# A change to a kernel

A Trainium2 kernel in Tile. Each change is traced through the code before it is run; then its result is given, and at the end why.

## The inputs

From the reference program:

~~~python
D_MODEL = 1024
BATCH = 1
SEQ = 256
DEPTH = 2
HEAD_DIM = 64
BLOCK = 128
ROPE_THETA = 10000.0
EPS = 1e-6
A_HEADS = 8
IDX_HEADS = 4
IDX_DIM = 64
TOPK_MAX = 256
B_Q_HEADS = 8
B_KV_HEADS = 2
WINDOW = 128
C_HEADS = 8
A_WIDTH = A_HEADS * HEAD_DIM
B_WIDTH = B_Q_HEADS * HEAD_DIM
B_KV_WIDTH = B_KV_HEADS * HEAD_DIM
C_WIDTH = C_HEADS * HEAD_DIM
SPLIT_SIZES = (
    A_WIDTH, A_WIDTH, A_WIDTH, A_WIDTH,
    IDX_HEADS * IDX_DIM, IDX_DIM, IDX_HEADS,
    B_WIDTH, B_KV_WIDTH, B_KV_WIDTH, B_WIDTH,
    C_WIDTH, C_WIDTH, C_WIDTH, C_WIDTH,
    D_MODEL, D_MODEL, D_MODEL,
)
D_IN = int(sum(SPLIT_SIZES))
SPLIT_OFFSETS = [int(o) for o in np.cumsum(SPLIT_SIZES)[:-1]]
CTX_LEN = 256
GRID_W = 64
N_MIXERS = 4
GROUP_W = D_MODEL // N_MIXERS
D_MIX = GROUP_W * N_MIXERS
HG_DK = 64
HG_DV = 64
HG_HEADS = GROUP_W // HG_DV
HG_CHUNK = 64
GA_HEADS = GROUP_W // HEAD_DIM
GA_KV = GA_HEADS // 2
DF_V = 64
DF_QK = DF_V // 2
DF_HEADS = GROUP_W // DF_V
WN_KV = WN_HEADS // 2
def setup_inputs(seed=0):
    out = dict(first_inputs(seed))
    for name, value in second_inputs(seed + 1).items():
        if name != "x":
            out[name + "_2"] = value
    return out
def setup_inputs(seed=0):
    import zlib
    import numpy as np
    out = dict(_drawn_inputs(seed))
    spreads = {}
    factors = {'norm_g': 8.0,
     'b_ada': 7.13,
     'sinks': 8.0,
     'w_br_a': 3.265,
     'w_br_b': 3.764,
     'final_g': 2.832,
     'ctx_2': 4.631,
     'b_ada_2': 8.0,
     'hg_lb_logits_2': 8.0,
     'hg_norm_g_2': 45.002,
     'ga_q_norm_g_2': 8.0,
     'ga_k_norm_g_2': 22.012,
     'df_lambda_2': 8.0,
     'df_subln_g_2': 64.0,
     'wn_sink_2': 64.0}
    for name, (base, spread) in spreads.items():
        noise = np.random.default_rng([zlib.crc32(name.encode()), seed]).standard_normal(out[name].shape)
        drawn = base * np.exp(spread * noise) if base else spread * noise
        out[name] = __import__('jax').numpy.asarray(drawn.astype(out[name].dtype))
    for name, factor in factors.items():
        out[name] = (out[name] * factor).astype(out[name].dtype)
    return out
~~~

## The kernel

This version passes the check below. Parts that the changes do not touch are left out, as marked.

~~~python
import math
from collections import deque
from contextlib import ExitStack
import concourse.bass as bass
import concourse.tile as tile
from concourse import mybir
F32 = mybir.dt.float32
F32R = mybir.dt.float32r
BF = mybir.dt.bfloat16
U8 = mybir.dt.uint8
AF = mybir.ActivationFunctionType
OP = mybir.AluOpType
AX = mybir.AxisListType
NEG = -1.0e30
FILL = -3.0e38
TAKEN = -3.3e38
TAKEN_TH = -3.2e38
EPS = 1e-6
LN_EPS = 1e-5
ALPHA = 4.0 ** 0.25
OFF1 = dict(aq=0, ak=512, av=1024, ag=1536, idx=2048, bq=2372, bkv=2884, bg=3140,
            cq=3652, ck=4164, cv=4676, cg=5188, ma=5700, mb=6724, mc=7748)
def _ap(t, base, dims):
    return bass.AP(tensor=t.tensor, offset=base.offset,
                   ap=[[base.ap[0][0], base.ap[0][1]]] + [list(d) for d in dims])
def _flat(t):
    n = len(t.shape)
    ax = "abcd"[:n - 1]
    return t.rearrange("p " + " ".join(ax) + " -> p (" + " ".join(ax) + ")")
_CF = (("sel4", (128,)), ("cs1", (2, 2, 64)), ("cfill", (128,)), ("ctri", (128,)), ("cs64", (2, 2, 64)),
       ("cs32", (2, 2, 32)), ("dmask", (4,)))
_CB = (("identb", (128,), BF), ("bandm", (3, 128), BF), ("gmask", (5, 32), U8), ("gmask32", (128,), U8),
       ("gmask64", (128,), U8))
class Halves:
    def __init__(self, ts):
        self.ts = ts
    def __getitem__(self, i):
        _, k = i[:2]
        if isinstance(k, int):
            return self.ts[k // 4][(i[0], k % 4) + tuple(i[2:])]
        h = k.start // 4
        return self.ts[h][(i[0], slice(k.start - 4 * h, k.stop - 4 * h)) + tuple(i[2:])]
    def parts(self):
        return [(t, slice(4 * h, 4 * h + 4)) for h, t in enumerate(self.ts)]
def _parts(t):
    return t.parts() if isinstance(t, Halves) else [(t, slice(0, 8))]
class Net:
    BUFS = {"th": 3, "pe": 3, "ro": 3, "rstd": 1, "score": 1, "adas": 1}
    def __init__(self, ctx, tc, I, out, dbg=None):
        self.tc, self.nc, self.I, self.out = tc, tc.nc, I, out
        self.dbg = dbg or (lambda *a: None)
        pool = lambda name, bufs, **k: ctx.enter_context(tc.tile_pool(name=name, bufs=bufs, **k))
        self.const = pool("const", 1)
        self.keep = pool("keep", 1)
# ... lines 55 to 63 left out
        self.py = pool("py", 1, space=ps)
        self.bg = deque()
        self.due = self.rate = 0.0
        self.spare = None
        self.nspare = 0
    def K(self, name, shape, dt=F32, tag=None):
        return self.keep.tile(shape, dt, name=name, tag=tag or name)
    def W(self, name, shape, dt=F32, tag=None):
        tag = tag or name
        return self.wk.tile(shape, dt, name=name, tag=tag, bufs=self.BUFS.get(tag))
    def P(self, pool, shape, dt=F32):
        return pool.tile(shape, dt, name="ps")
    def halves(self, name):
        return Halves([self.K(name + t, [128, 4, 256], tag=t) for t in ("t3a", "t3b")])
    def pair(self, name, tags):
        return tuple(self.K(name + s, [128, 8, 256], F32R, tag=t) for s, t in zip("hl", tags))
    def mm(self, o, l, r, start=True, stop=True):
        self.nc.tensor.matmul(o, l, r, start=start, stop=stop, skip_group_check=True)
    def T(self, o, i):
        n = i.shape[0]
        self.nc.tensor.transpose(o, i, self.ident[:n, :n])
    def split(self, h, l, x, eng="s"):
        if eng == "s":
            self.nc.scalar.activation(h, x, AF.Copy)
        else:
            self.nc.vector.tensor_copy(h, x)
        self.nc.vector.tensor_tensor(l, x, h, op=OP.subtract)
    def load_consts(self):
        nc, I, C = self.nc, self.I, self.const
        pc = self.W("pc", [24, 128], tag="rstd")
        nc.sync.dma_start(out=pc[0:8], in_=I["c"].rearrange("b (k p) -> (b k) p", p=128))
        nc.sync.dma_start(out=pc[8:16], in_=I["c_2"].rearrange("b (k p) -> (b k) p", p=128))
        nc.sync.dma_start(out=pc[16:24], in_=I["c_ctx_2"].rearrange("(k p) -> k p", p=128))
        self.ident = C.tile([128, 128], F32, name="ident")
        nc.sync.dma_start(out=self.ident, in_=I["ident"])
        colC = C.tile([128, 24], F32, name="colC")
        self.cs = C.tile([128, 8, 32], F32, name="cs")
        nc.vector.memset(self.cs, 0.0)
        p = self.P(self.tr, [128, 512])
        self.T(p[:, :24], pc)
        nc.vector.tensor_copy(colC, p[:, :24])
        th = C.tile([128, 24], F32, name="cth")
        nc.scalar.activation(th, colC, AF.Tanh, scale=0.5)
        for j in range(3):
            o = 8 * j
            nc.vector.scalar_tensor_tensor(self.cs[:, :, j], th[:, o:o + 8], 1.0, colC[:, o:o + 8],
                                           op0=OP.add, op1=OP.mult)
    def load_cols(self):
        nc, I, C = self.nc, self.I, self.const
        self.xin = self.K("xin", [128, 2, 1024], tag="t2")
        nc.sync.dma_start(out=self.xin, in_=I["x"].rearrange("b (t p) d -> p (b t) d", p=128))
        pb = self.W("pb", [96, 128], tag="rstd")
        nc.sync.dma_start(out=pb[0:48], in_=I["b_ada"].rearrange("l (k p) -> (l k) p", p=128))
        nc.sync.dma_start(out=pb[48:96], in_=I["b_ada_2"].rearrange("l (k p) -> (l k) p", p=128))
        pa = self.W("score", [68, 128])
        nc.sync.dma_start(out=pa[0:8], in_=I["final_g"].rearrange("(k p) -> k p", p=128))
        for r, n in ((8, "norm_g"), (24, "ln_g_2"), (40, "ln_b_2")):
            nc.sync.dma_start(out=pa[r:r + 16], in_=I[n].rearrange("l (k p) -> (l k) p", p=128))
        for r, n in ((56, "hg_norm_g_2"), (58, "df_subln_g_2")):
            for s in range(2):
                nc.sync.dma_start(out=pa[r:r + 2, 64 * s:64 * s + 64], in_=I[n])
        nc.sync.dma_start(out=pa[60:68], in_=I["hg_lb_logits_2"].rearrange("l d (k p) -> (l d k) p", p=128))
        self.colA = C.tile([128, 68], F32, name="colA")
        self.colB = C.tile([128, 96], F32, name="colB")
        for src, dst in ((pb, self.colB), (pa, self.colA)):
            n = src.shape[0]
            p = self.P(self.tr, [128, 512])
            self.T(p[:, :n], src)
            nc.vector.tensor_copy(dst, p[:, :n])
    def more_consts(self):
        nc, I, C, V = self.nc, self.I, self.const, self.nc.vector
        cf = C.tile([128, sum(math.prod(n) for _, n in _CF)], F32, name="cf")
        nc.sync.dma_start(out=cf, in_=I["cf"])
        cb = self.K("cb", [128, sum(math.prod(n) for _, n, _ in _CB)], tag="at")
        nc.sync.dma_start(out=cb, in_=I["cb"])
# ... lines 139 to 147 left out
        for name, shape, dt in _CB:
            n = math.prod(shape)
            t = C.tile([128, n], dt, name="c_" + name)
# ... lines 151 to 155 left out
        def bc(name, n, src, t=None):
            t = t if t is not None else C.tile([128, n], F32, name="b_" + name)
            nc.sync.dma_start(out=t, in_=bass.AP(tensor=src.tensor, offset=src.offset, ap=[[0, 128], [1, n]]))
            return t
        self.sink1 = bc("sinks", 16, I["sinks"])
        self.sink2 = bc("wn_sink_2", 8, I["wn_sink_2"])
        self.gq = bc("gaq", 128, I["ga_q_norm_g_2"])
        self.gk = bc("gak", 128, I["ga_k_norm_g_2"])
        dfl = bc("dfl", 256, I["df_lambda_2"], self.K("dfl", [128, 256], tag="b2"))
        self.ones = C.tile([128, 32], F32, name="ones")
        V.memset(self.ones, 1.0)
        self.nones = C.tile([128, 128], F32, name="nones")
        V.memset(self.nones, -1.0)
        self.eps = C.tile([128, 2], F32, name="eps")
        V.memset(self.eps[:, 0:1], EPS)
        V.memset(self.eps[:, 1:2], LN_EPS)
        self.mhalf = C.tile([128, 8], F32, name="mhalf")
        V.memset(self.mhalf, -0.5)
        self.nsink1 = C.tile([128, 16], F32, name="nsink1")
        V.tensor_scalar(self.nsink1, self.sink1, -1.0, None, op0=OP.mult)
        self.nsink2 = C.tile([128, 8], F32, name="nsink2")
        V.tensor_scalar(self.nsink2, self.sink2, -1.0, None, op0=OP.mult)
        d = dfl.rearrange("p (l a b d) -> p (l a) b d", l=2, a=2, b=2)
        pr = self.W("rstd", [128, 4, 32])
        V.tensor_tensor(pr, d[:, :, 0], d[:, :, 1], op=OP.mult)
        sm = C.tile([128, 4], F32, name="lamsm")
        V.tensor_reduce(sm, pr, axis=AX.X, op=OP.add)
        nc.scalar.activation(sm, sm, AF.Exp)
        self.nlam = C.tile([128, 2], F32, name="nlam")
        self.lam_init = [0.8 - 0.6 * math.exp(-0.3 * l) for l in range(2)]
# ... lines 186 to 191 left out
        m = C.tile([128, 4], F32, name="lbm")
        V.tensor_tensor(m, lb[:, 0], lb[:, 1], op=OP.max)
        e = C.tile([128, 2, 4], F32, name="lbe")
# ... lines 195 to 199 left out
        lbs = C.tile([128, 2, 4], F32, name="lbs")
# ... lines 201 to 203 left out
        self.fB = C.tile([128, 2, 4], F32, name="fB")
        self.fA = C.tile([128, 2, 4], F32, name="fA")
        V.tensor_scalar(self.fB, lbs, -0.5, 0.5, op0=OP.mult, op1=OP.add)
        V.tensor_tensor(self.fA, self.fB, lbs, op=OP.add)
    def raw(self, ap, k0, c0, n, spare=False):
        if spare and self.spare:
            w = self.K("wsp", [128, 4, 256], tag=self.spare[self.nspare % len(self.spare)])
            self.nspare += 1
        else:
            w = self.wr.tile([128, 4, 256], F32, name="wr", tag="wr")
        self.nc.sync.dma_start(out=w[:, :, :n], in_=ap[k0 * 128:k0 * 128 + 512, c0:c0 + n].rearrange(
            "(k p) n -> p k n", p=128))
        return w
    def wtile(self, ap, c0, n=256, kt=8):
        hs, ls = [], []
        for k in range(0, kt, 4):
            r = self.raw(ap, k, c0, n)
            h = self.wh.tile([128, 4, 256], F32R, name="wh", tag="wh")
            l = self.wl.tile([128, 4, 256], F32R, name="wl", tag="wl")
            self.split(h[:, :, :n], l[:, :, :n], r[:, :, :n])
            hs.append(h)
            ls.append(l)
        return tuple(lambda k, c=slice(0, n), t=t: t[k // 4][:, k % 4, c] for t in (hs, ls))
    def after_tile(self):
        self.due += self.rate
        while self.due >= 1 and self.bg:
            self.due -= 1
            self.bg.popleft()()
    def proj_tok(self, w, n, u):
        p = self.P(self.pj, [128, 2, 256])
        for t in range(2):
            ts = slice(t * 128, t * 128 + 128)
            for k in range(8):
                for i, (a, b) in enumerate(((0, 0), (1, 0), (0, 1))):
                    self.mm(p[:, t, :n], u[a][:, k, ts], w[b](k), start=k == 0 and i == 0,
                            stop=k == 7 and i == 2)
        return p
    def proj_ch(self, w, u, kt=8):
        p = self.P(self.pj, [128, 2, 256])
        for j in range(2):
            cs = slice(j * 128, j * 128 + 128)
            for k in range(kt):
                for i, (a, b) in enumerate(((0, 0), (1, 0), (0, 1))):
                    self.mm(p[:, j, :], w[b](k, cs), u[a][:, k, :], start=k == 0 and i == 0,
                            stop=k == kt - 1 and i == 2)
        return p
    def to_channels(self, src, dst):
        for k in range(0, 8, 2):
            p = self.P(self.tr, [128, 2, 256])
            for j in range(2):
                for t in range(2):
                    self.T(p[:, j, 128 * t:128 * t + 128], src[:, t, (k + j) * 128:(k + j) * 128 + 128])
            self.nc.scalar.activation(dst[:, k:k + 2], p, AF.Copy)
    def ada(self, l, blk):
        nc = self.nc
        nv = 1 if blk == 1 else 2
        wa = self.I["w_ada" if blk == 1 else "w_ada_2"][l]
        v0 = blk - 1
        mod = self.const.tile([128, 24, nv], F32, name=f"mod{blk}{l}")
        def job(n):
            bias = self.colB[:, 48 * (blk - 1) + 24 * l:48 * (blk - 1) + 24 * l + 24]
            p = self.P(self.pj, [128, 512])
            for k in range(8):
                if k % 4 == 0:
                    w = self.raw(wa, k, n * 256, 256, True)
                g = 32 * (k % 4)
                self.mm(p[g:g + 32, :256], self.cs[:, k, :], w[:, k % 4, :], start=k < 4, stop=k >= 4)
            sb = self.W("adas", [128, 256])
            nc.scalar.activation(sb, p[:, :256], AF.Copy)
            pc = self.P(self.tr, [128, 2, 4, 32])
            for j in range(2):
                self.T(pc[:, j].rearrange("p g v -> p (g v)"), sb[:, 128 * j:128 * j + 128])
            r = self.W("adar", [128, 2, nv])
            nc.vector.tensor_reduce(r, pc[:, :, :, v0:v0 + nv].rearrange("p j g v -> p j v g"), axis=AX.X, op=OP.add)
            nc.vector.scalar_tensor_tensor(mod[:, 2 * n:2 * n + 2, :], r, 0.5,
                                           bias[:, 2 * n:2 * n + 2][:, :, None].to_broadcast([128, 2, nv]),
                                           op0=OP.mult, op1=OP.add)
        return mod, [lambda n=n: job(n) for n in range(12)]
    def chan_sum(self, x, square=False):
        p = self.P(self.lg, [128, 512])
        for k in range(8):
            if square and k % 2 == 0:
                q = self.W("th", [128, 2, 256])
                self.nc.scalar.activation(q, x[:, k:k + 2], AF.Square)
            g = 32 * (k % 4)
            self.mm(p[g:g + 32, :256], self.ones, q[:, k % 2] if square else x[:, k], start=k < 4, stop=k >= 4)
        sb = self.W("th", [128, 256])
        self.nc.scalar.activation(sb, p[:, :256], AF.Copy)
        p = self.P(self.lg, [128, 512])
        self.mm(p[:, :256], self.sel4, sb)
        return p[:, :256]
    def rstd_row(self, s, eps):
        nc = self.nc
        r = self.W("rstd", [128, 256])
        nc.scalar.preload_act_table_set("natural_log_exp_and_others")
        nc.scalar.activation(r, s, AF.Ln, scale=1.0 / 1024, bias=self.eps[:, eps:eps + 1])
        nc.scalar.activation(r, r, AF.Exp, scale=-0.5)
        return r
    def rstd_small(self, r, ss):
        self.nc.vector.tensor_scalar(r, ss, 1.0 / 64, EPS, op0=OP.mult, op1=OP.add)
        self.nc.gpsimd.tensor_tensor(r, r, self.mhalf[:, :r.shape[1]], op=OP.pow)
    def rope(self, dst, src, H, cs, D=64, axial=False, dup=False):
        V = self.nc.vector
        n = H * D
        src = src[:, :, :n]
        q = D // 4 if axial else D // 2
        t2 = self.W("rt2", [128, 2, 256])
        hd = lambda a: a.rearrange("p t (h d) -> p t h d", h=H)
        t1 = hd(t2[:, :, n:2 * n]) if dup else dst
        V.tensor_tensor(t1, hd(src), cs[:, :, 0][:, :, None, :].to_broadcast([128, 2, H, D]), op=OP.mult)
        t2 = t2[:, :, :n]
        if axial or H == 2:
            nb = 2 if axial else 1
            sw = lambda a, t: a[:, t].rearrange("p (h b a d) -> p h b a d", h=H, b=nb, a=2)
            for t in range(2):
                V.tensor_tensor(sw(t2, t), sw(src, t)[:, :, :, ::-1],
                                cs[:, t, 1].rearrange("p (b a d) -> p b a d", b=nb, a=2)[:, None]
                                .to_broadcast([128, H, nb, 2, q]), op=OP.mult)
        else:
            sw = lambda a: a.rearrange("p t (h a d) -> p t h a d", h=H, a=2)
            V.tensor_tensor(sw(t2), sw(src)[:, :, :, ::-1],
                            cs[:, :, 1].rearrange("p t (a d) -> p t a d", a=2)[:, :, None]
                            .to_broadcast([128, 2, H, 2, q]), op=OP.mult)
        b = hd(t2)
        if dup:
            a, b = (v[:, :, :, None].to_broadcast([128, 2, H, 2, D]) for v in (t1, b))
            for t in range(2):
                V.tensor_tensor(dst[:, t], a[:, t], b[:, t], op=OP.add)
        else:
            V.tensor_tensor(dst, t1, b, op=OP.add)
    def tok_to_ch(self, dst, src, scale=1.0, n=2):
        p = self.P(self.tr, [128, 2, 2, 128])
        for j in range(n):
            for t in range(2):
                self.T(p[:, j, t], src[:, t, 128 * j:128 * j + 128])
        self.nc.scalar.activation(dst, p[:, :n].rearrange("p j t n -> p j (t n)"), AF.Copy, scale=scale)
# ... lines 340 to 344 left out
        sl = slice(hs[0], hs[-1] + 1, hs[1] - hs[0] if nh > 1 else 1)
# ... lines 346 to 353 left out
    def p_times_v(self, e, hs, L, y, v):
        nst = L // 128
        p = self.P(self.tr, [128, 4, 128])
        ef = e.rearrange("p h (s c) -> p (h s) c", c=128)
        nb = ef.shape[1]
        for b in range(nb):
            self.T(p[:, b, :], ef[:, b, :])
        pt = self.W("pt", [128, 4, 128])
        self.nc.scalar.activation(pt[:, :nb], p[:, :nb], AF.Copy)
        for j, h in enumerate(hs):
            for s in range(nst):
                self.mm(y[:, h, :], pt[:, j * nst + s, :], v(h, s), start=s == 0, stop=s == nst - 1)
    def softmax_scale(self, nm, ss, H, sink=None):
        nc = self.nc
        if sink is not None:
            es = self.W("es", [128, 8])[:, :H]
            nc.vector.tensor_tensor(es, nm, sink, op=OP.add)
            nc.scalar.activation(es, es, AF.Exp)
            nc.vector.tensor_tensor(ss, ss, es, op=OP.add)
        r = self.W("rec", [128, 8])[:, :H]
        nc.vector.reciprocal(r, ss)
        return r
    def y_scale(self, y, r, H, tag=None):
        ysb = self.K("ys", [128, H, 64], tag=tag) if tag else self.W("ysb", [128, H, 64])
        self.nc.vector.tensor_tensor(ysb, y, r[:, :, None].to_broadcast([128, H, 64]), op=OP.mult)
        return ysb
    def stat(self, name):
        return self.W(name, [128, 8])
    def gate_silu(self, dst, p):
        nc = self.nc
        th = self.W("th", [128, 2, 256])
        nc.scalar.activation(th, p, AF.Tanh, scale=0.5)
        nc.vector.scalar_tensor_tensor(dst, th, 1.0, p, op0=OP.add, op1=OP.mult)
    def affine_split(self, h, l, x, scale, bias, r=None):
        V = self.nc.vector
        for k in range(8):
            t = self.W("af", [128, 256])
            if r is None:
                V.tensor_scalar(t, x[:, k], scale[:, k:k + 1], None, op0=OP.mult)
            else:
                V.scalar_tensor_tensor(t, x[:, k], scale[:, k:k + 1], r, op0=OP.mult, op1=OP.mult)
            self.nc.scalar.activation(h[:, k], t, AF.Identity, bias=bias[:, k:k + 1])
            V.scalar_tensor_tensor(l[:, k], t, bias[:, k:k + 1], h[:, k], op0=OP.add, op1=OP.subtract)
    def block1(self, l, xT, mod):
        nc, V, A = self.nc, self.nc.vector, self.nc.scalar
        wi = self.I["w_in"][l]
        r = self.rstd_row(self.chan_sum(xT, True), 0)
        g1 = self.W("g1", [128, 8])
        V.scalar_tensor_tensor(g1, mod[:, 8:16, 0], 1.0, self.colA[:, 8 + 8 * l:16 + 8 * l], op0=OP.add, op1=OP.mult)
        u = self.pair("u", ("uh", "ul"))
        self.affine_split(u[0], u[1], xT, g1, mod[:, 0:8, 0], r)
        def tiles(nm, n):
            for i in range(n):
                yield i, self.wtile(wi, OFF1[nm] + 256 * i)
                self.after_tile()
        f2 = lambda t: t.rearrange("p t h d -> p t (h d)")
        iqT = self.K("iqT", [128, 3, 256], tag="s3")
        iws = self.K("iws", [128, 2, 4])
        w = self.wtile(wi, OFF1["idx"])
        ro = self.W("ro", [128, 2, 4, 64])
        self.rope(ro, self.proj_tok(w, 256, u), 4, self.cs1)
        self.tok_to_ch(iqT[:, 0:2], f2(ro))
        w = self.wtile(wi, OFF1["idx"] + 256, 68)
        p = self.proj_tok(w, 68, u)
        A.activation(iws, p[:, :, 64:68], AF.Copy, scale=1.0 / 16)
        ro = self.W("ro", [128, 2, 4, 64])
        self.rope(ro[:, :, 0:2].rearrange("p t (h a) d -> p t h a d", h=1), p, 1, self.cs1, dup=True)
        self.tok_to_ch(iqT[:, 2:3], f2(ro), n=1)
        madd = []
        for t in range(2):
            L = 128 * (t + 1)
            S = self.W("score", [128, 256])[:, :L]
# ... lines 426 to 457 left out
        Y = {m: tuple(self.K("y" + m + s, [128, 4, 256], F32R, tag=t) for s, t in zip("hl", tg))
             for m, tg in (("a", ("a1", "a2")), ("c", ("a4", "a5")), ("b", ("a7", "a3")))}
        def gate(m):
            for i, w in tiles(m + "g", 2):
                self.gate_silu(gT[m][:, 2 * i:2 * i + 2], self.proj_ch(w, u))
# ... lines 463 to 522 left out
    def finish1(self, ys, gT, Y):
        for t in range(2):
            p = self.P(self.tr, [128, 4, 128])
            src = ys[t].rearrange("p h d -> p (h d)")
            for j in range(4):
                self.T(p[:, j, :], src[:, 128 * j:128 * j + 128])
            ts = slice(t * 128, t * 128 + 128)
            y = self.W("th", [128, 4, 128])
            self.nc.vector.tensor_tensor(y, p, gT[:, :, ts], op=OP.mult)
            self.split(Y[0][:, :, ts], Y[1][:, :, ts], y)
    def causal_softmax(self, H, tags, qT, kT, v, mask, sink=None, nsink=None):
        ys = []
        for t in range(2):
            L = 128 * (t + 1)
# ... lines 537 to 543 left out
                def logits(p):
                    for j, h in enumerate(hs):
                        b = 64 * (h % 2)
                        self.mm(p[:, j, :], qT[b:b + 64, h // 2, t * 128:t * 128 + 128], kT(h)[:, :L],
                                start=j == 0, stop=False)
                    self.mm(p, self.identb, m[:, None, :L].to_broadcast([128, nh, L]), start=False, stop=True)
# ... lines 550 to 554 left out
    def stick(self, qT, kT, v, g, Y):
        nc, V, A = self.nc, self.nc.vector, self.nc.scalar
        sl = [(slice(None), slice(None), slice(128 * s, 256)) for s in range(2)]
        for q in range(2):
            es = self.K("ste", [128, 4, 2, 256], tag="at")
            for a in range(2):
# ... lines 561 to 564 left out
                for s in range(2):
                    p = self.P(self.lg, [128, 2, 256])
                    for j in range(2):
                        c = 2 * q + j
                        self.mm(p[:, j, 128 * s:], kT[b:b + 64, c, s * 128:s * 128 + 128],
                                qT[b:b + 64, c, 128 * s:], start=j == 0, stop=False)
                    self.mm(p[:, :, 128 * s:128 * s + 128], self.identb,
                            self.bandm[:, 0:1].to_broadcast([128, 2, 128]), start=False, stop=True)
                    ps.append(p)
                    A.activation(xs[s], p[sl[s]], AF.Abs)
                A.activation(x, x, AF.Exp, scale=-1.0)
                A.activation(x, x, AF.Ln, bias=1.0)
                for s in range(2):
                    V.scalar_tensor_tensor(xs[s], ps[s][sl[s]], 0.0, xs[s], op0=OP.max, op1=OP.add)
                for s in range(2):
                    self.mm(ps[s][sl[s]], self.ctri, xs[s], start=False, stop=True)
                    if s == 0:
                        self.mm(ps[0][sl[1]], self.nones, xs[1], start=False, stop=True)
                    A.activation(es[:, 2 * a + s][sl[s]], ps[s][sl[s]], AF.Exp)
            y = self.P(self.py, [128, 2, 256])
            for j in range(2):
# ... lines 586 to 593 left out
    def mod_cols(self, g, b, mod, v):
        V = self.nc.vector
# ... lines 596 to 607 left out
    def residual(self, n, g, b, name):
        V = self.nc.vector
# ... lines 610 to 621 left out
        d = self.dram.tile([128, 8, 256], F32, name=name)
# ... lines 623 to 625 left out
    def norm_layer(self, x):
        V = self.nc.vector
        s = self.chan_sum(x)
        for k in range(0, 8, 2):
            V.scalar_tensor_tensor(x[:, k:k + 2], s[:, None, :].to_broadcast([128, 2, 256]), -1.0 / 1024,
                                   x[:, k:k + 2], op0=OP.mult, op1=OP.add)
        r = self.rstd_row(self.chan_sum(x, True), 1)
        for k in range(0, 8, 2):
            V.tensor_tensor(x[:, k:k + 2], x[:, k:k + 2], r[:, None, :].to_broadcast([128, 2, 256]), op=OP.mult)
    def forget(self, l, d, p, FT, KT):
        V = self.nc.vector
        th = self.W("th", [128, 2, 256])
        self.nc.scalar.activation(th, p, AF.Tanh, scale=0.5)
        for c in range(2):
            i = 2 * d + c
            V.tensor_scalar(FT[:, 1 - d, c], th[:, c], self.fB[:, l, i:i + 1], self.fA[:, l, i:i + 1],
                            op0=OP.mult, op1=OP.add)
        V.tensor_scalar(KT[:, d], FT[:, 1 - d], -0.5, 0.5, op0=OP.mult, op1=OP.add)
    def gla(self, FT, KT, QT, out, state, S0, v, atag, ytag):
        nc, V, A = self.nc, self.nc.vector, self.nc.scalar
# ... lines 646 to 650 left out
        def rhs(h, t0, w, b):
            a = QT[64 * (h % 2):64 * (h % 2) + 64, 0, h // 2, t0:t0 + 1]
            return _ap(QT, a, [[2 * b, w // (2 * b)], [512 + b, 2], [1, b]])
# ... lines 654 to 668 left out
        def diag_view(a, base, st):
            return _ap(att, att[:, 0, a, 0, base:base + 1], [[256, 2], [st, 2], [1, 128]])
# ... lines 671 to 756 left out
    def sumsq(self, y):
        sq = self.W("th", [128, 8, 64])
        self.nc.scalar.activation(sq, y, AF.Square)
        ss = self.W("ssq", [128, 8])
        self.nc.vector.tensor_reduce(ss, sq, axis=AX.X, op=OP.add)
        return ss
# ... lines 763 to 770 left out
                def logits(p):
                    for j, h in enumerate(hs):
                        b = 64 * (h % 2)
                        self.mm(p[:, j, :], qT[b:b + 64, h // 2, t * 128:t * 128 + 128],
                                kT[b:b + 64, h // 2, k0:k0 + L], start=j == 0, stop=masks is None)
                    if masks is not None:
                        m, st = masks[t]
                        self.mm(p[:, :, 128 * st:128 * st + 128], self.identb, m, start=False, stop=True)
# ... lines 779 to 788 left out
    def diff(self, l, qT, kT, k0, L, v, ytag):
        V = self.nc.vector
# ... lines 791 to 802 left out
                    def logits(p):
                        for j, m in enumerate(ms):
                            self.mm(p[:, j, :], qz[:, m], kT[:, ct, k0:k0 + L])
# ... lines 806 to 814 left out
        V.tensor_tensor(sq, sq, r, op=OP.mult)
        V.tensor_tensor(sq, sq, r, op=OP.mult)
        self.rstd_small(sq, sq)
        V.tensor_tensor(r, r, sq, op=OP.mult)
        return self.y_scale(y, r, 8, ytag)
    def finish2(self, ys, g, gain=None):
        V = self.nc.vector
        p = self.P(self.tr, [128, 2, 2, 128])
        src = ys.rearrange("p (t h) d -> p t (h d)", t=2)
        for j in range(2):
            for t in range(2):
                self.T(p[:, j, t], src[:, t, 128 * j:128 * j + 128])
        p = p.rearrange("p j t n -> p j (t n)")
        if gain is None:
            V.tensor_tensor(g, p, g, op=OP.mult)
        else:
            V.scalar_tensor_tensor(g, p, gain, g, op0=OP.mult, op1=OP.mult)
    def qk_gain(self, l):
        V = self.nc.vector
# ... lines 834 to 844 left out
    def block2(self, l, R, H, mod, context_done):
        nc, V, A = self.nc, self.nc.vector, self.nc.scalar
        wi = self.I["w_in_2"][l]
# ... lines 848 to 851 left out
        k0L = {"x": (0, 512), "c": (256, 256)}
        f2 = lambda t: t.rearrange("p t h d -> p t (h d)")
        csq, csk = self.qk_gain(l)
        G, ys = {}, {}
        def gate(m):
            w = self.wtile(wi, 2816 + 256 * m)
            for s in qs:
                self.gate_silu(G[s][:, 2 * m:2 * m + 2], self.proj_ch(w, H[s]))
            self.after_tile()
        FT, KT, QT, ai = {}, {}, {}, {}
        for s, tg in (("c", ("a4", "a5", "a6", "n1")), ("x", ("a1", "a2", "a3", "b1"))):
            FT[s], KT[s], QT[s] = (self.K(n + s, [128, 2, 2, 256], tag=t) for n, t in zip(("FT", "KT", "QT"), tg))
            ai[s] = self.K("ai" + s, [128, 2, 256], tag=tg[3])
        for d in range(2):
            w = self.wtile(wi, 512 + 256 * d)
            for s in st:
                self.forget(l, d, self.proj_ch(w, H[s]), FT[s], KT[s])
# ... lines 869 to 982 left out
        def mixer_c(s):
            k0, L = k0L[s]
            vo = 2 * si[s]
            ys["C", s] = self.diff(l, qC[:, si[s]], kC, k0, L, lambda h, q: vC[:, vo + q, 64 * h:64 * h + 64],
                                   "a3" if s == "x" else "a2")
        def mixer_d(s):
            k0, L = k0L[s]
            vo = 2 * si[s]
            ys["D", s] = self.gqa(qD[:, si[s]], kD, k0, L,
                                  lambda h, q: vD[:, vo + q, 64 * (h // 2):64 * (h // 2) + 64],
                                  "a1" if s == "x" else "a6",
                                  masks=[(self.bandm[:, 1], 1), (self.bandm[:, 2], 0)] if s == "x" else None,
                                  sink=self.sink2[:, 4 * l:4 * l + 4], nsink=self.nsink2[:, 4 * l:4 * l + 4])
        def finish(s, names):
            for m in names:
                i = 2 * "ABCD".index(m)
                self.finish2(ys[m, s], G[s][:, i:i + 2], gains[m])
        self.spare = None
# ... lines 1001 to 1014 left out
        g2 = self.W("g2", [128, 8, 2])
        V.tensor_scalar(g2, mod[:, 16:24], 0.5, None, op0=OP.mult)
        for s in qs:
            if s == "x":
                self.dbg(f"G{s}{l}", G[s])
            Y = self.pair("y" + s, {"x": ("uh", "ul"), "c": ("t1", "t2")}[s])
            for k in range(0, 8, 2):
                self.split(Y[0][:, k:k + 2], Y[1][:, k:k + 2], G[s][:, k:k + 2])
            X = self.K("Xx", [128, 8, 256], tag="xT") if s == "x" else self.halves("X")
# ... lines 1024 to 1037 left out
def build(ctx, tc, I, out, dbg=None):
    N = Net(ctx, tc, I, out, dbg)
    nc = N.nc
    def flush():
        while N.bg:
            N.bg.popleft()()
    N.load_consts()
    mod, jobs = N.ada(0, 1)
    N.spare = ["t3a", "t3b", "a1", "a2", "a3", "a4", "a5", "a6"]
    for n in range(4):
        if n == 0:
            N.load_cols()
        jobs[n]()
        jobs[n + 4]()
        if n == 0:
            xT = N.K("xT", [128, 8, 256])
            N.to_channels(N.xin, xT)
    N.more_consts()
    N.spare = ["t3a", "t3b"]
    N.bg.extend(jobs[8:])
    for l in range(2):
        nmod, jobs = N.ada(1, 1) if l == 0 else N.ada(0, 2)
        N.bg.extend(jobs)
        N.rate = 0.42 if l == 0 else 0.3
        N.block1(l, xT, mod)
        flush()
        mod = nmod
    cin = N.K("cin", [128, 2, 1024], tag="t1")
    nc.sync.dma_start(out=cin, in_=I["ctx_2"].rearrange("b (t p) d -> p (b t) d", p=128))
    X = N.halves("cT")
    N.to_channels(cin, X)
    H, R = {}, {}
    def stream(l, s, x, g, b, mod):
        H[s] = N.pair("h" + s, {"x": ("uh", "ul"), "c": ("t1", "t2")}[s])
        sc, bi = N.mod_cols(g, b, mod, 0 if s == "x" else 1)
        N.affine_split(H[s][0], H[s][1], x, sc, bi)
        if s == "x" or l == 0:
            R[s] = N.residual(x, g, b, f"res{s}{l}")
    stream(0, "c", X, None, None, mod)
    r = N.rstd_row(N.chan_sum(xT, True), 0)
    for k in range(0, 8, 2):
        nc.vector.tensor_tensor(xT[:, k:k + 2], xT[:, k:k + 2], r[:, None, :].to_broadcast([128, 2, 256]), op=OP.mult)
    stream(0, "x", xT, N.colA[:, 0:8], None, mod)
    nmod, jobs = N.ada(1, 2)
    N.bg.extend(jobs)
    N.rate = 1.1
    ln = lambda l: (N.colA[:, 24 + 8 * l:32 + 8 * l], N.colA[:, 40 + 8 * l:48 + 8 * l])
    def context_done(x):
        flush()
        stream(1, "c", x, *ln(0), nmod)
    xT = N.block2(0, R, H, mod, context_done)
    stream(1, "x", xT, *ln(0), nmod)
    xT = N.block2(1, R, H, nmod, None)
    g, b = ln(1)
    for k in range(8):
        nc.scalar.activation(xT[:, k], xT[:, k], AF.Identity, bias=b[:, k:k + 1], scale=g[:, k:k + 1])
    o = N.K("o", [128, 2, 1024], tag="t1")
    for t in range(2):
        for k in range(0, 8, 4):
# ... lines 1097 to 1101 left out
_INS = ["x", "c", "norm_g", "w_ada", "b_ada", "w_in", "sinks", "w_br_a", "w_br_b", "w_br_c", "w_out", "final_g",
        "c_2", "ctx_2", "c_ctx_2", "w_in_2", "w_out_2", "w_ada_2", "b_ada_2", "ln_g_2", "ln_b_2", "hg_lb_logits_2",
        "hg_norm_g_2", "ga_q_norm_g_2", "ga_k_norm_g_2", "df_lambda_2", "df_subln_g_2", "wn_sink_2"]
def _constants():
# ... lines 1106 to 1109 left out
    def table(cos_ang, dim, signs):
        a = cos_ang.astype(np.float64)
        c, s = np.cos(a).astype(f), (np.sin(a).astype(f) * signs).astype(f)
        return np.ascontiguousarray(np.stack([c, s], 1).reshape(2, 128, 2, dim).transpose(1, 0, 2, 3))
# ... lines 1114 to 1116 left out
    for dim in (64, 32):
        d = dim // 2
        inv = np.power(10000.0, -np.arange(0, d, 2) / d).astype(f)
        row, col = np.repeat(np.arange(4, dtype=f), 64), np.tile(np.arange(64, dtype=f), 4)
        r, c = row[:, None] * inv, col[:, None] * inv
        out[f"cs{dim}"] = table(np.concatenate([r, r, c, c], 1), dim,
                                np.tile(np.repeat([-1, 1], d // 2), 2).astype(f))
    p, q = i[:, None], i[None, :]
    add = lambda ok: np.where(ok, 0.0, NEG)
    out["bandm"] = np.ascontiguousarray(np.stack(
        [add(q > p), add(q <= p), add(q >= p)], 1).astype(f))
    out["cfill"] = np.where(q <= p, 0.0, FILL).astype(f)
    out["ctri"] = np.where(p >= q, -1.0, 0.0).astype(f)
    s32, t32 = (i % 32)[:, None], np.arange(32)[None, :]
    x = s32 ^ t32
    top = lambda v, b: (v >= b) & (v < 2 * b)
    out["gmask"] = np.ascontiguousarray(np.stack([top(x, b) for b in (1, 2, 4, 8, 16)], 1).astype(f))
    out["gmask32"] = top(p ^ q, 32).astype(f)
    out["gmask64"] = top(p ^ q, 64).astype(f)
    out["dmask"] = np.where(p // 32 == np.arange(4)[None], 32 ** -0.5, 0).astype(f)
    out["sel4"] = np.repeat((i % 32 == 0).astype(f)[:, None], 128, 1)
    pack = lambda names: np.ascontiguousarray(np.concatenate([out[n].reshape(128, -1) for n in names], 1))
    return {"ident": out["ident"], "cf": pack([n for n, _ in _CF]), "cb": pack([n for n, _, _ in _CB])}
def kernel(**inputs):
    import numpy as np
    import concourse.bacc as bacc
    from concourse.bass_utils import run_bass_kernel_spmd
    nc = bacc.Bacc("TRN2", target_bir_lowering=False, num_devices=1)
    arrays = {n: np.ascontiguousarray(inputs[n]) for n in _INS}
    arrays.update(_constants())
    I = {n: nc.dram_tensor(n, a.shape, mybir.dt.from_np(a.dtype), kind="ExternalInput").ap()
         for n, a in arrays.items()}
    out = nc.dram_tensor("out", (1, 256, 1024), F32, kind="ExternalOutput").ap()
    with tile.TileContext(nc, schedule_with_timeline_sim=True) as tc:
        with ExitStack() as ctx:
            build(ctx, tc, I, out)
    r = run_bass_kernel_spmd(nc, [arrays], core_ids=[0])
    return r.results[0]["out"]
~~~

## The check

Each version is built for the chip and then run in the instruction-level simulator with its race detector on. The run must end, and the outputs must be finite and agree with the reference within bounds. A version can fail by a data race, a semaphore race, a deadlock, NaN or inf, wrong values, a read of memory that it has not written, or a refusal by the build. The simulator fills memory that was never written with NaN and refuses most reads of bytes that still belong to an earlier tile. Tile gives a tile its slot at its first write; tiles of one tag take their slots in the order in which the code first writes them, while other ready work may be reordered; a deadlock over slots is found when the kernel is built.

## Change 1, to the kernel above

~~~diff
--- before.py
+++ after.py
@@ -27,7 +27,7 @@
     n = len(t.shape)
     ax = "abcd"[:n - 1]
     return t.rearrange("p " + " ".join(ax) + " -> p (" + " ".join(ax) + ")")
-_CF = (("sel4", (128,)), ("cs1", (2, 2, 64)), ("cfill", (128,)), ("ctri", (128,)), ("cs64", (2, 2, 64)),
+_CF = (("cs1", (2, 2, 64)), ("cfill", (128,)), ("ctri", (128,)), ("cs64", (2, 2, 64)),
        ("cs32", (2, 2, 32)), ("dmask", (4,)))
 _CB = (("identb", (128,), BF), ("bandm", (3, 128), BF), ("gmask", (5, 32), U8), ("gmask32", (128,), U8),
        ("gmask64", (128,), U8))
@@ -96,6 +96,16 @@
         nc.sync.dma_start(out=pc[16:24], in_=I["c_ctx_2"].rearrange("(k p) -> k p", p=128))
         self.ident = C.tile([128, 128], F32, name="ident")
         nc.sync.dma_start(out=self.ident, in_=I["ident"])
+        self.colB = C.tile([128, 96], F32, name="colB")
+        self.sel4 = C.tile([128, 128], F32, name="sel4")
+        nc.vector.memset(self.sel4, 0.0)
+        for g in range(0, 128, 32):
+            nc.vector.memset(self.sel4[g:g + 1], 1.0)
+        self.ones = C.tile([128, 32], F32, name="ones")
+        nc.vector.memset(self.ones, 1.0)
+        self.eps = C.tile([128, 2], F32, name="eps")
+        nc.vector.memset(self.eps[:, 0:1], EPS)
+        nc.vector.memset(self.eps[:, 1:2], LN_EPS)
         colC = C.tile([128, 24], F32, name="colC")
         self.cs = C.tile([128, 8, 32], F32, name="cs")
         nc.vector.memset(self.cs, 0.0)
@@ -110,11 +120,11 @@
                                            op0=OP.add, op1=OP.mult)
     def load_cols(self):
         nc, I, C = self.nc, self.I, self.const
-        self.xin = self.K("xin", [128, 2, 1024], tag="t2")
-        nc.sync.dma_start(out=self.xin, in_=I["x"].rearrange("b (t p) d -> p (b t) d", p=128))
         pb = self.W("pb", [96, 128], tag="rstd")
         nc.sync.dma_start(out=pb[0:48], in_=I["b_ada"].rearrange("l (k p) -> (l k) p", p=128))
         nc.sync.dma_start(out=pb[48:96], in_=I["b_ada_2"].rearrange("l (k p) -> (l k) p", p=128))
+        self.xin = self.K("xin", [128, 2, 1024], tag="t2")
+        nc.sync.dma_start(out=self.xin, in_=I["x"].rearrange("b (t p) d -> p (b t) d", p=128))
         pa = self.W("score", [68, 128])
         nc.sync.dma_start(out=pa[0:8], in_=I["final_g"].rearrange("(k p) -> k p", p=128))
         for r, n in ((8, "norm_g"), (24, "ln_g_2"), (40, "ln_b_2")):
@@ -124,7 +134,6 @@
                 nc.sync.dma_start(out=pa[r:r + 2, 64 * s:64 * s + 64], in_=I[n])
         nc.sync.dma_start(out=pa[60:68], in_=I["hg_lb_logits_2"].rearrange("l d (k p) -> (l d k) p", p=128))
         self.colA = C.tile([128, 68], F32, name="colA")
-        self.colB = C.tile([128, 96], F32, name="colB")
         for src, dst in ((pb, self.colB), (pa, self.colA)):
             n = src.shape[0]
             p = self.P(self.tr, [128, 512])
@@ -162,13 +171,8 @@
         self.gq = bc("gaq", 128, I["ga_q_norm_g_2"])
         self.gk = bc("gak", 128, I["ga_k_norm_g_2"])
         dfl = bc("dfl", 256, I["df_lambda_2"], self.K("dfl", [128, 256], tag="b2"))
-        self.ones = C.tile([128, 32], F32, name="ones")
-        V.memset(self.ones, 1.0)
         self.nones = C.tile([128, 128], F32, name="nones")
         V.memset(self.nones, -1.0)
-        self.eps = C.tile([128, 2], F32, name="eps")
-        V.memset(self.eps[:, 0:1], EPS)
-        V.memset(self.eps[:, 1:2], LN_EPS)
         self.mhalf = C.tile([128, 8], F32, name="mhalf")
         V.memset(self.mhalf, -0.5)
         self.nsink1 = C.tile([128, 16], F32, name="nsink1")
@@ -176,7 +180,7 @@
         self.nsink2 = C.tile([128, 8], F32, name="nsink2")
         V.tensor_scalar(self.nsink2, self.sink2, -1.0, None, op0=OP.mult)
         d = dfl.rearrange("p (l a b d) -> p (l a) b d", l=2, a=2, b=2)
-        pr = self.W("rstd", [128, 4, 32])
+        pr = self.K("pr", [128, 4, 32], tag="b1")
         V.tensor_tensor(pr, d[:, :, 0], d[:, :, 1], op=OP.mult)
         sm = C.tile([128, 4], F32, name="lamsm")
         V.tensor_reduce(sm, pr, axis=AX.X, op=OP.add)
@@ -214,10 +218,10 @@
         self.nc.sync.dma_start(out=w[:, :, :n], in_=ap[k0 * 128:k0 * 128 + 512, c0:c0 + n].rearrange(
             "(k p) n -> p k n", p=128))
         return w
-    def wtile(self, ap, c0, n=256, kt=8):
+    def wtile(self, ap, c0, n=256, kt=8, pre=None):
         hs, ls = [], []
         for k in range(0, kt, 4):
-            r = self.raw(ap, k, c0, n)
+            r = pre[k // 4] if pre else self.raw(ap, k, c0, n)
             h = self.wh.tile([128, 4, 256], F32R, name="wh", tag="wh")
             l = self.wl.tile([128, 4, 256], F32R, name="wl", tag="wl")
             self.split(h[:, :, :n], l[:, :, :n], r[:, :, :n])
@@ -229,6 +233,11 @@
         while self.due >= 1 and self.bg:
             self.due -= 1
             self.bg.popleft()()
+    def fill(self, n, tags):
+        keep, self.spare = self.spare, tags
+        for _ in range(min(n, len(self.bg))):
+            self.bg.popleft()()
+        self.spare = keep
     def proj_tok(self, w, n, u):
         p = self.P(self.pj, [128, 2, 256])
         for t in range(2):
@@ -260,14 +269,15 @@
         wa = self.I["w_ada" if blk == 1 else "w_ada_2"][l]
         v0 = blk - 1
         mod = self.const.tile([128, 24, nv], F32, name=f"mod{blk}{l}")
-        def job(n):
+        def load(n):
+            return [self.raw(wa, k, n * 256, 256, True) for k in (0, 4)]
+        def job(n, ws=None):
+            ws = ws or load(n)
             bias = self.colB[:, 48 * (blk - 1) + 24 * l:48 * (blk - 1) + 24 * l + 24]
             p = self.P(self.pj, [128, 512])
             for k in range(8):
-                if k % 4 == 0:
-                    w = self.raw(wa, k, n * 256, 256, True)
                 g = 32 * (k % 4)
-                self.mm(p[g:g + 32, :256], self.cs[:, k, :], w[:, k % 4, :], start=k < 4, stop=k >= 4)
+                self.mm(p[g:g + 32, :256], self.cs[:, k, :], ws[k // 4][:, k % 4, :], start=k < 4, stop=k >= 4)
             sb = self.W("adas", [128, 256])
             nc.scalar.activation(sb, p[:, :256], AF.Copy)
             pc = self.P(self.tr, [128, 2, 4, 32])
@@ -278,13 +288,15 @@
             nc.vector.scalar_tensor_tensor(mod[:, 2 * n:2 * n + 2, :], r, 0.5,
                                            bias[:, 2 * n:2 * n + 2][:, :, None].to_broadcast([128, 2, nv]),
                                            op0=OP.mult, op1=OP.add)
-        return mod, [lambda n=n: job(n) for n in range(12)]
+        return mod, [lambda ws=None, n=n: job(n, ws) for n in range(12)], load
     def chan_sum(self, x, square=False):
         p = self.P(self.lg, [128, 512])
         for k in range(8):
             if square and k % 2 == 0:
                 q = self.W("th", [128, 2, 256])
-                self.nc.scalar.activation(q, x[:, k:k + 2], AF.Square)
+                ins = self.nc.scalar.activation(q, x[:, k:k + 2], AF.Square)
+                if k == 4:
+                    self.last = ins
             g = 32 * (k % 4)
             self.mm(p[g:g + 32, :256], self.ones, q[:, k % 2] if square else x[:, k], start=k < 4, stop=k >= 4)
         sb = self.W("th", [128, 256])
@@ -292,11 +304,15 @@
         p = self.P(self.lg, [128, 512])
         self.mm(p[:, :256], self.sel4, sb)
         return p[:, :256]
+    def log_exp(self, ins):
+        with self.tc.issue_after(ins.ins):
+            p = self.nc.scalar.preload_act_table_set("natural_log_exp_and_others")
+        return self.tc.issue_after(p.ins)
     def rstd_row(self, s, eps):
         nc = self.nc
         r = self.W("rstd", [128, 256])
-        nc.scalar.preload_act_table_set("natural_log_exp_and_others")
-        nc.scalar.activation(r, s, AF.Ln, scale=1.0 / 1024, bias=self.eps[:, eps:eps + 1])
+        with self.log_exp(self.last):
+            nc.scalar.activation(r, s, AF.Ln, scale=1.0 / 1024, bias=self.eps[:, eps:eps + 1])
         nc.scalar.activation(r, r, AF.Exp, scale=-0.5)
         return r
     def rstd_small(self, r, ss):
@@ -394,14 +410,18 @@
                 V.scalar_tensor_tensor(t, x[:, k], scale[:, k:k + 1], r, op0=OP.mult, op1=OP.mult)
             self.nc.scalar.activation(h[:, k], t, AF.Identity, bias=bias[:, k:k + 1])
             V.scalar_tensor_tensor(l[:, k], t, bias[:, k:k + 1], h[:, k], op0=OP.add, op1=OP.subtract)
-    def block1(self, l, xT, mod):
+    def block1(self, l, xT, mod, pre):
         nc, V, A = self.nc, self.nc.vector, self.nc.scalar
         wi = self.I["w_in"][l]
         r = self.rstd_row(self.chan_sum(xT, True), 0)
         g1 = self.W("g1", [128, 8])
-        V.scalar_tensor_tensor(g1, mod[:, 8:16, 0], 1.0, self.colA[:, 8 + 8 * l:16 + 8 * l], op0=OP.add, op1=OP.mult)
+        for n in range(0, 8, 2):
+            V.scalar_tensor_tensor(g1[:, n:n + 2], mod[:, 8 + n:10 + n, 0], 1.0,
+                                   self.colA[:, 8 + 8 * l + n:10 + 8 * l + n], op0=OP.add, op1=OP.mult)
         u = self.pair("u", ("uh", "ul"))
         self.affine_split(u[0], u[1], xT, g1, mod[:, 0:8, 0], r)
+        if l == 1:
+            self.fill(4, ["a4", "a5", "a6", "g1", "g2", "g3", "t3a", "t3b"])
         def tiles(nm, n):
             for i in range(n):
                 yield i, self.wtile(wi, OFF1[nm] + 256 * i)
@@ -409,7 +429,7 @@
         f2 = lambda t: t.rearrange("p t h d -> p t (h d)")
         iqT = self.K("iqT", [128, 3, 256], tag="s3")
         iws = self.K("iws", [128, 2, 4])
-        w = self.wtile(wi, OFF1["idx"])
+        w = self.wtile(wi, OFF1["idx"], pre=pre)
         ro = self.W("ro", [128, 2, 4, 64])
         self.rope(ro, self.proj_tok(w, 256, u), 4, self.cs1)
         self.tok_to_ch(iqT[:, 0:2], f2(ro))
@@ -571,9 +591,10 @@
                     self.mm(p[:, :, 128 * s:128 * s + 128], self.identb,
                             self.bandm[:, 0:1].to_broadcast([128, 2, 128]), start=False, stop=True)
                     ps.append(p)
-                    A.activation(xs[s], p[sl[s]], AF.Abs)
-                A.activation(x, x, AF.Exp, scale=-1.0)
-                A.activation(x, x, AF.Ln, bias=1.0)
+                    ins = A.activation(xs[s], p[sl[s]], AF.Abs)
+                with self.log_exp(ins):
+                    A.activation(x, x, AF.Exp, scale=-1.0)
+                    A.activation(x, x, AF.Ln, bias=1.0)
                 for s in range(2):
                     V.scalar_tensor_tensor(xs[s], ps[s][sl[s]], 0.0, xs[s], op0=OP.max, op1=OP.add)
                 for s in range(2):
@@ -858,6 +879,7 @@
             for s in qs:
                 self.gate_silu(G[s][:, 2 * m:2 * m + 2], self.proj_ch(w, H[s]))
             self.after_tile()
+        self.fill(4, ["a7", "g1", "g2", "g3"])
         FT, KT, QT, ai = {}, {}, {}, {}
         for s, tg in (("c", ("a4", "a5", "a6", "n1")), ("x", ("a1", "a2", "a3", "b1"))):
             FT[s], KT[s], QT[s] = (self.K(n + s, [128, 2, 2, 256], tag=t) for n, t in zip(("FT", "KT", "QT"), tg))
@@ -1038,29 +1060,29 @@
 def build(ctx, tc, I, out, dbg=None):
     N = Net(ctx, tc, I, out, dbg)
     nc = N.nc
-    def flush():
-        while N.bg:
+    def flush(left=0):
+        while len(N.bg) > left:
             N.bg.popleft()()
     N.load_consts()
-    mod, jobs = N.ada(0, 1)
-    N.spare = ["t3a", "t3b", "a1", "a2", "a3", "a4", "a5", "a6"]
+    mod, jobs, load = N.ada(0, 1)
+    N.spare = ["t3a", "t3b", "a1", "a2", "a3", "a4", "a5", "a6", "a7", "g1", "g2", "g3", "n2", "t1"]
+    ws = {n: load(n) for n in (0, 4)}
+    N.load_cols()
+    xT = N.K("xT", [128, 8, 256])
+    N.to_channels(N.xin, xT)
     for n in range(4):
-        if n == 0:
-            N.load_cols()
-        jobs[n]()
-        jobs[n + 4]()
-        if n == 0:
-            xT = N.K("xT", [128, 8, 256])
-            N.to_channels(N.xin, xT)
+        for m in (n, n + 4):
+            jobs[m](ws.get(m))
+    pre = [N.raw(N.I["w_in"][0], k, OFF1["idx"], 256) for k in (0, 4)]
     N.more_consts()
     N.spare = ["t3a", "t3b"]
     N.bg.extend(jobs[8:])
     for l in range(2):
-        nmod, jobs = N.ada(1, 1) if l == 0 else N.ada(0, 2)
+        nmod, jobs, _ = N.ada(1, 1) if l == 0 else N.ada(0, 2)
         N.bg.extend(jobs)
-        N.rate = 0.42 if l == 0 else 0.3
-        N.block1(l, xT, mod)
-        flush()
+        N.rate = 0.32 if l == 0 else 0.2
+        N.block1(l, xT, mod, pre if l == 0 else None)
+        flush(4)
         mod = nmod
     cin = N.K("cin", [128, 2, 1024], tag="t1")
     nc.sync.dma_start(out=cin, in_=I["ctx_2"].rearrange("b (t p) d -> p (b t) d", p=128))
@@ -1078,12 +1100,12 @@
     for k in range(0, 8, 2):
         nc.vector.tensor_tensor(xT[:, k:k + 2], xT[:, k:k + 2], r[:, None, :].to_broadcast([128, 2, 256]), op=OP.mult)
     stream(0, "x", xT, N.colA[:, 0:8], None, mod)
-    nmod, jobs = N.ada(1, 2)
+    nmod, jobs, _ = N.ada(1, 2)
     N.bg.extend(jobs)
-    N.rate = 1.1
+    N.rate = 0.8
     ln = lambda l: (N.colA[:, 24 + 8 * l:32 + 8 * l], N.colA[:, 40 + 8 * l:48 + 8 * l])
     def context_done(x):
-        flush()
+        flush(4)
         stream(1, "c", x, *ln(0), nmod)
     xT = N.block2(0, R, H, mod, context_done)
     stream(1, "x", xT, *ln(0), nmod)
@@ -1134,7 +1156,6 @@
     out["gmask32"] = top(p ^ q, 32).astype(f)
     out["gmask64"] = top(p ^ q, 64).astype(f)
     out["dmask"] = np.where(p // 32 == np.arange(4)[None], 32 ** -0.5, 0).astype(f)
-    out["sel4"] = np.repeat((i % 32 == 0).astype(f)[:, None], 128, 1)
     pack = lambda names: np.ascontiguousarray(np.concatenate([out[n].reshape(128, -1) for n in names], 1))
     return {"ident": out["ident"], "cf": pack([n for n, _ in _CF]), "cb": pack([n for n, _, _ in _CB])}
 def kernel(**inputs):
~~~

### Trace

1. The diff, hunk by hunk.
 - `_CF` loses `sel4`, so `cf` shrinks by 128 columns.
 - `load_consts` creates `colB`, `sel4`, `ones` and `eps` in the const pool, with memsets.
 - `load_cols` reorders the `xin` and `pb` loads and no longer creates `colB`.
 - `more_consts` drops `ones` and `eps`; `pr` moves from work tag `rstd` to keep tag `b1`.
 - `wtile` takes `pre`; `fill` is new.
 - `ada` splits out `load`, both raws now precede the matmuls, and a third value is returned.
 - `chan_sum` stores `self.last`; `log_exp` is new; `rstd_row` and `stick` use it.
 - `block1` takes `pre`, splits `g1` in four, and fills 4 jobs at `l == 1`.
 - `block2` fills 4 jobs into `a7,g1,g2,g3`.
 - `build` reorders the prologue, adds six spare tags, lowers the rates and leaves up to 4 jobs at flushes.
 - `_constants` loses `sel4`.

2. Is `sel4` still the same matrix? The old table was 1 in every column of rows with i % 32 == 0. The new code memsets all to 0.0, then `self.sel4[g:g + 1]` to 1.0 for g = 0, 32, 64, 96. Those are the same four rows, each starting a quadrant. The two writes overlap in the tile, so Tile orders them. `pack` goes by `_CF` names, and the tile width is summed from the same `_CF`, so removing both entries agrees: no key is left dangling in printed code. The loop that unpacks `cf` is left out.

3. Are the moved names written before their first reads? `colB` is allocated in `load_consts` and written in `load_cols` by `nc.vector.tensor_copy(dst, p[:, :n])`. Its first reader is `bias` in `job`; `build` calls `load_cols()` before any `jobs[m]`, whereas `load(n)` touches no `colB`. `ones`, `sel4` and `eps` are first read in block1's `chan_sum` and `rstd_row`, long after `load_consts`. `colA` also precedes `g1`.

4. Job arithmetic. `load(n)` gives two tiles, k = 0 and k = 4; `ws[k // 4][:, k % 4, :]` takes index 0 for k = 0..3 and 1 for k = 4..7, as the old `w` did. `start=k < 4` and the rows `g = 32 * (k % 4)` do not change, so each quadrant has its start matmul and one accumulation. The lambda binds `n=n` and `ws=None`; `popleft()()` passes nothing, so `ws or load(n)` loads. `ws.get(m)` returns lists for 0 and 4 and None otherwise.

5. Can the prologue's slots lock? Fourteen tags rotate. Preloads 0 and 4 take `t3a,t3b,a1,a2`. Jobs 1, 5, 2, 6, 3 take `a3` to `a6`, `a7`, `g1` to `g3`, `n2`, `t1`: ten tiles. Job 7 wraps to `t3a,t3b`, whose earlier readers are job 0's matmuls, issued already. `xin` sits in `t2`, absent from the list. `cin` takes `t1` much later. With two tags, a later job loads `t3a` and `t3b` together: two distinct slots, whose readers are the previous job's matmuls.

6. `pre` holds two `wr` tiles across `more_consts`. Which later `wr` tile could come ahead of its read? In block1 `l == 0`, `chan_sum`, `rstd_row` and `affine_split` call no `raw`, and `fill` is skipped. The first `wtile` reads `pre[0]`, `pre[1]` with the same column and width 256 as before. Both can be in flight together only with at least two `wr` slots; once `spare` is None, the same holds for `load`. The pool's count is left out, so it stays unproved.

7. Which jobs stay behind each flush, and are their columns needed earlier?
 - Entering block1 l = 0, the queue is ada(0,1) 8..11 and then ada(1,1) 0..11: 16. At rate 0.32, four pops need 13 `tiles` trips (0.32·13 = 4.16). By the `OFF1` widths the layer has about 33 full tiles, so columns 16:24 come before a use at the end; the exact use is left out.
 - `flush(4)` leaves at most ada(1,1) 8..11. Block1 l = 1 reads `mod[:, 0:16]` first, from jobs 0..7, done. The queue is extended to at most 16 and `fill(4)` pops the oldest four, with all that is left of ada(1,1) 8..11, before any tile.
 - The next `flush(4)` leaves at most ada(0,2) 8..11. `stream` goes through `mod_cols`, which is left out; block1's layout places shift and scale in 0:16 and the gate in 16:24. block2's `fill(4, ...)` writes what is left of 16:24, ahead of `g2`, which reads `mod[:, 16:24]`.
 - `context_done` leaves at most ada(1,2) 8..11; later `after_tile` calls may pop some, and `fill` in block2 l = 1 takes `min(n, len(self.bg))`. All twelve run.

8. Does `fill` take a slot whose tile is still to be read in later code? In block1 l = 1 the live tiles at that line are `u` (`uh,ul`), `xT`, and small work tiles. `a4,a5,a6` held `Y` of the previous call, read by its end; `t3a,t3b` held spare weights. The work `g1` of `block1` is in another pool from keep tag `g1`. In block2, `H` sits in `uh,ul,t1,t2` and `R` in DRAM; `FT`, `KT`, `QT` and `ai` come after. `csq, csk` come before `fill`, and their tags are inside `qk_gain`, left out: were one in `g1`, its later readers would block the slot. Nothing printed places them there. Eight raws over four tags merely reuse slots read by earlier jobs' matmuls.

9. `pr` in `b1` is 512 bytes per partition; `ai["x"]` there is 2 KiB, much later. `dfl` is in `b2`. No overlap. A `wsp` tile is 4 KiB; the sizes of `n2` and the g tags are partly unseen, so a space total cannot be formed.

10. `log_exp`: does a preload order form a loop? The edges are Square k = 4 → preload → Ln, and in `stick`, Abs → preload → Exp, Ln. Each runs forward in code order on ScalarE. Every `rstd_row` in print follows `chan_sum(..., True)`, so `self.last` exists. Square k = 6 and the Copy may land after the preload. The Trainium skill (ScalarE: Activation LUTs) says a missing function writes garbage without fault, but also that the back end inserts a load before each activation needing one, and that cheap functions such as copy are in every set. Values do not depend on this order.

11. The four `g1` slices cover columns 0:8 with matching `mod` 8:16 and `colA` slices. `ada` unpacks at all three call sites use three names. Those close.

12. Weighing: no printed line gives a wrong value or an unwritten read. The riskiest access is block2's `fill` into `a7,g1,g2,g3`, closed as far as printed by the live tiles being in `uh,ul,t1,t2` and by `g2` being computed after it; what remains is unseen tags and space, which would show as a deadlock or a refusal. The forecast is a pass.

Verdict before the run: it passes the check (chance of passing: 75 in 100).

### Result

The version passed the check.

## Why change 1 passed

A near version read memory that it had not written, or went out of bounds:

~~~text
RuntimeError: Attempt to read data for sbuf tensor colB_93 (id: 8) accessed memory that's uninitialized
~~~

From that version to this one (the hunks that bear on the fault; 14 others are left out):

~~~diff
--- before.py
+++ after.py
@@ -98,4 +98,13 @@
         nc.sync.dma_start(out=self.ident, in_=I["ident"])
         self.colB = C.tile([128, 96], F32, name="colB")
+        self.sel4 = C.tile([128, 128], F32, name="sel4")
+        nc.vector.memset(self.sel4, 0.0)
+        for g in range(0, 128, 32):
+            nc.vector.memset(self.sel4[g:g + 1], 1.0)
+        self.ones = C.tile([128, 32], F32, name="ones")
+        nc.vector.memset(self.ones, 1.0)
+        self.eps = C.tile([128, 2], F32, name="eps")
+        nc.vector.memset(self.eps[:, 0:1], EPS)
+        nc.vector.memset(self.eps[:, 1:2], LN_EPS)
         colC = C.tile([128, 24], F32, name="colC")
         self.cs = C.tile([128, 8, 32], F32, name="cs")
@@ -261,12 +270,13 @@
         v0 = blk - 1
         mod = self.const.tile([128, 24, nv], F32, name=f"mod{blk}{l}")
-        def job(n):
+        def load(n):
+            return [self.raw(wa, k, n * 256, 256, True) for k in (0, 4)]
+        def job(n, ws=None):
+            ws = ws or load(n)
             bias = self.colB[:, 48 * (blk - 1) + 24 * l:48 * (blk - 1) + 24 * l + 24]
             p = self.P(self.pj, [128, 512])
             for k in range(8):
-                if k % 4 == 0:
-                    w = self.raw(wa, k, n * 256, 256, True)
                 g = 32 * (k % 4)
-                self.mm(p[g:g + 32, :256], self.cs[:, k, :], w[:, k % 4, :], start=k < 4, stop=k >= 4)
+                self.mm(p[g:g + 32, :256], self.cs[:, k, :], ws[k // 4][:, k % 4, :], start=k < 4, stop=k >= 4)
             sb = self.W("adas", [128, 256])
             nc.scalar.activation(sb, p[:, :256], AF.Copy)
@@ -1039,27 +1061,27 @@
     N = Net(ctx, tc, I, out, dbg)
     nc = N.nc
-    def flush():
-        while N.bg:
+    def flush(left=0):
+        while len(N.bg) > left:
             N.bg.popleft()()
     N.load_consts()
-    mod, jobs = N.ada(0, 1)
-    N.spare = ["t3a", "t3b", "a1", "a2", "a3", "a4", "a5", "a6"]
+    mod, jobs, load = N.ada(0, 1)
+    N.spare = ["t3a", "t3b", "a1", "a2", "a3", "a4", "a5", "a6", "a7", "g1", "g2", "g3", "n2", "t1"]
+    ws = {n: load(n) for n in (0, 4)}
+    N.load_cols()
+    xT = N.K("xT", [128, 8, 256])
+    N.to_channels(N.xin, xT)
     for n in range(4):
-        jobs[n]()
-        jobs[n + 4]()
-        if n == 0:
-            N.load_cols()
-            xT = N.K("xT", [128, 8, 256])
-            N.to_channels(N.xin, xT)
-        if n == 2:
-            N.more_consts()
+        for m in (n, n + 4):
+            jobs[m](ws.get(m))
+    pre = [N.raw(N.I["w_in"][0], k, OFF1["idx"], 256) for k in (0, 4)]
+    N.more_consts()
     N.spare = ["t3a", "t3b"]
     N.bg.extend(jobs[8:])
     for l in range(2):
-        nmod, jobs = N.ada(1, 1) if l == 0 else N.ada(0, 2)
+        nmod, jobs, _ = N.ada(1, 1) if l == 0 else N.ada(0, 2)
         N.bg.extend(jobs)
-        N.rate = 0.42 if l == 0 else 0.3
-        N.block1(l, xT, mod)
-        flush()
+        N.rate = 0.32 if l == 0 else 0.2
+        N.block1(l, xT, mod, pre if l == 0 else None)
+        flush(4)
         mod = nmod
     cin = N.K("cin", [128, 2, 1024], tag="t1")
~~~

The easiest place to break was `colB`. `job` reads it through `bias = self.colB[:, 48 * (blk - 1) + 24 * l:...]`, and its only printed writer is `nc.vector.tensor_copy(dst, p[:, :n])` in `load_cols`. Creating the tile earlier in `load_consts` makes the name exist, but writes no bytes.

In this version `build` runs `ws = {n: load(n) for n in (0, 4)}`, then `N.load_cols()`, then the loop with `jobs[m](ws.get(m))`. No job precedes the write; the weight loads that do come from `load`, which does not touch `colB`.

The near version ran `jobs[0]()` and `jobs[4]()` first and called `N.load_cols()` under `if n == 0:` afterwards. Its message names `colB_93` as uninitialized. The reader is not named. It is likely the `scalar_tensor_tensor` of job 0, which takes columns 0:2 of `bias` before any code that writes them.

The deciding rule comes from the code's order and the message: a read traced before the tile's first write has no producer to wait for. `ones`, `eps` and `sel4` are likewise memset in `load_consts`, ahead of `chan_sum` and `rstd_row`.

On a chip. No chip run of this version is shown, and a pass in the simulator leaves that open.

The trace in hindsight. The forecast was right. Step 3 decided it: it names the writer of `colB`, its first reader, and `load_cols()` standing before any `jobs[m]`. Step 12 ranked `fill` in `block2` as riskier, though the near run broke on `colB`.

Step 8 is false in "`a4,a5,a6` held `Y` of the previous call": the printed tags of `Y` are `a1,a2`, `a4,a5` and `a7,a3`, so `a6` is not among them. 

Steps 6, 7, 8 and 9 left open the `wr` depth, the use of the gate columns, the tags inside `qk_gain` and the space total, all on left-out lines. The pass settles these for this build and its simulated run.

To carry over. When a prologue is reordered and a tile's creation is moved ahead of the code that fills it, find the instruction that writes the tile and check that it is traced before the first job that reads it; the earlier `tile()` call supplies no data.
